# A change to a kernel

A Trainium2 kernel in raw Bass. Each change is traced through the code before it is run; then its result is given, and at the end why.

## The inputs

From the reference program:

~~~python
D_MODEL = 1024
BATCH = 1
SEQ = 128
DEPTH = 1
DEC_BATCH = 1
DEC_SEQ = 512
PAST_LEN = 128
GRID_W = 64
EPS = 1e-6
NEG_BIG = -1e30
MAX_EXP_ARG = 80.0
CHUNK = 32
MIX_W = D_MODEL // 2
H_A = 4
DH_A = MIX_W // H_A
H_B = 4
DK_B = MIX_W // H_B
DV_B = MIX_W // H_B
H_C = 4
DK_C = MIX_W // (2 * H_C)
DV_C = MIX_W // H_C
R_C = 16
GLA_TAU = 16.0
H_D = 4
DH_D = MIX_W // H_D
CONV_W = 4
LRU_C = 8.0
N_BRANCH = 4
MLSTM_F_BIAS = 3.0
N_KEYS = 128
N_EXPERTS = N_KEYS * N_KEYS
PEER_HEADS = 8
PEER_DK = 256
PEER_TOPK = 16
PEER_BLOCK = 128
POS_BASE = 10000.0
N_IN = sum(width for _, width in SEGMENTS)
kernel_name = 'hybrid_bidir_recurrent_peer_diffusion_step'
~~~

The reference program's inputs, by name, type and shape:

~~~text
x_prompt: float32 [1, 128, 1024]
x_sample: float32 [1, 512, 1024]
state_mlstm_C: float32 [1, 1, 2, 4, 128, 128]
state_mlstm_n: float32 [1, 1, 2, 4, 128]
state_mlstm_m: float32 [1, 1, 2, 4]
state_hgrn_S: float32 [1, 1, 2, 4, 128, 128]
state_gla_S: float32 [1, 1, 2, 4, 64, 128]
state_lru_h: float32 [1, 1, 2, 512]
c: float32 [1, 1024]
c_ctx: float32 [1024]
norm1_g: float32 [1, 1024]
norm2_g: float32 [1, 1024]
final_norm_g: float32 [1024]
w_mod: float32 [1, 1024, 6144]
b_mod: float32 [1, 6144]
w_in: float32 [1, 1024, 11312]
b_in: float32 [1, 11312]
w_gla_up: float32 [1, 2, 16, 256]
b_gla_up: float32 [1, 2, 256]
hgrn_lower_bounds: float32 [1, 2, 512]
conv_w: float32 [1, 4, 512]
conv_b: float32 [1, 512]
lru_w_a: float32 [1, 2, 4, 128, 128]
lru_b_a: float32 [1, 2, 512]
lru_w_x: float32 [1, 2, 4, 128, 128]
lru_b_x: float32 [1, 2, 512]
lru_lambda: float32 [1, 2, 512]
w_branch: float32 [1, 4, 512, 1024]
w_out: float32 [1, 1024, 1024]
peer_w_q: float32 [1, 1024, 2048]
peer_sub_keys: float32 [1, 8, 2, 128, 128]
peer_u: float32 [1, 16384, 1024]
peer_v: float32 [1, 16384, 1024]
~~~

## The kernel

This version passes the check below. Parts that the changes do not touch are left out, as marked.

~~~python
from contextlib import ExitStack
import numpy as np
import concourse.bass as bass
from concourse import mybir
F32 = mybir.dt.float32
F32R = mybir.dt.float32r
U32 = mybir.dt.uint32
U8 = mybir.dt.uint8
ALU = mybir.AluOpType
ACT = mybir.ActivationFunctionType
AX = mybir.AxisListType
P = 128
D = 1024
KD = D // P
TS, TP = 512, 128
TOK = TS + TP
NT = TOK // P
W = 512
HEADS = 4
HALF = TOK // 2
# ... lines 21 to 23 left out
NBR = 4
PH = 8
TOPK = 16
NKEY = 128
RING = 4
# ... lines 29 to 41 left out
SLABS = {}
# ... lines 43 to 47 left out
    SLABS[_n] = _at
# ... lines 49 to 68 left out
def build_kernel(nc, x_in, slabs, vec_in, cst_in, lvl_in, wsm_in, rowv_in, up_in, tokb_in, c0_in, s0b_in, s0c_in,
                 lruw_in, sk_in, u_in, v_in, y_out, c_out, n_out, m_out, sb_out, sc_out, h_out, gmap, tmap, xpark):
    with ExitStack() as ctx:
        def sem(name):
            return ctx.enter_context(nc.semaphore(name))
        def sb(name, shape, dt=F32):
            return ctx.enter_context(nc.sbuf_tensor(name, shape, dt))
        ps = ctx.enter_context(nc.psum_tensor("ps", [P, 8, 512], F32))
        def at(name, word, shape, dt=F32):
            return nc.alloc_sbuf_tensor_at(name, shape, dt, offset=at0 + 4 * word)
# ... lines 79 to 161 left out
        r_s = ybr[:].rearrange("p n h t -> p (n h t)").rearrange("p (n g e) -> p n g e", n=NT, g=16)
        rk = Carve(at("routing", 20480, [P, 9104])[:], 9104)
# ... lines 164 to 175 left out
        NOH = 16
# ... lines 177 to 179 left out
        g_stage = at("map_stage", 41104, [P, 2, P, QT])
        g_one = r_c.rearrange("p h c -> p (h c)")
        e_h = at("expert_h", 0, [P, 2, KD, TOK], F32R)
# ... lines 183 to 188 stand in the diff
        e_vraw = at("expert_v", 25600, [P, 4, D])
        e_v = at("expert_v_parts", 29696, [P, 2, 2, 4, D], F32R)
        PARTS = ((0, 0), (1, 0), (0, 1))
# ... lines 192 to 195 left out
        full = [sem(f"psum_full{i}") for i in range(4)]
        free = [sem(f"psum_free{i}") for i in range(4)]
        slab_in = [sem(f"slab_in{i}") for i in range(RING)]
# ... lines 199 to 206 left out
        h_done = sem("h_ready")
# ... lines 208 to 210 left out
        def S(name):
            if name not in names:
                names[name] = sem(name)
            return names[name]
# ... lines 215 to 217 left out
            def next(self, among=(0, 1, 2, 3)):
                s = among[self.r % len(among)]
                self.r += 1
                self.n[s] += 1
                return s, self.n[s]
        def halves(slot):
            return ps[:, 2 * slot:2 * slot + 2, 0:HALF]
        def two(ap):
            return ap.rearrange("p (a b) -> p a b", a=2)
        def bank(slot):
            return ps[:, 2 * slot, :]
# ... lines 229 to 234 stand in the diff
            .rearrange("p (d l t) -> p d l t", d=2, l=len(LEVELS))
        wk = Carve(work, 20750)
# ... lines 237 to 245 left out
        a_v = wk.take(2560).rearrange("p (n c) -> p n c", n=NT)
        a_C0 = wk.take(1024).rearrange("p (d h e) -> p d h e", d=2, h=4)
        a_kT = wk.take(512)
        a_gc = wk.take(40).rearrange("p (d n h) -> p d n h", d=2, n=NT)
# ... lines 250 to 292 left out
        map_slots = {}
        u_sem, t_sem, g_sem = ([sem(f'{n}_in{i}') for i in range(2)] for n in ('expert_u', 'activations', 'map'))
        v_sem = [sem(f'expert_v_in{i}') for i in range(4)]
        t_out = [sem(f'activations_out{i}') for i in range(2)]
        map_out = [sem(f'map_out{i}') for i in range(2)]
# ... lines 298 to 306 left out
        def _(pe):
            sl = Slots()
            def slab_wait(i):
                pe.wait_ge(slab_in[i % RING], 16 * (i // RING + 1))
            def claim(g):
                if g[1] > 1:
                    pe.wait_ge(free[g[0]], g[1] - 1)
            def wide(g, pairs, m=P):
                claim(g)
                for a in range(2):
                    for i, (lhs, rhs) in enumerate(pairs):
                        mm = nc.tensor.matmul(ps[0:m, 2 * g[0] + a, 0:HALF], lhs, rhs[:, a * HALF:(a + 1) * HALF],
                                              start=(i == 0), stop=(i == len(pairs) - 1))
                mm.then_inc(full[g[0]], 1)
            def project(name, base=0, n=None):
                for c in range(n):
                    i = SLABS[name] + (base + c) // 2
                    slab_wait(i)
                    w = slab(i)
                    o = ((base + c) % 2) * P
# ... lines 327 to 332 stand in the diff
                    slab_wait(i)
                    for t in range(NT):
                        g = sl.next()
                        claim(g)
                        for k in range(KD):
                            mm = nc.tensor.matmul(bank(g[0])[:, 0:256], h[:, k, t * P:(t + 1) * P], slab(i)[:, k, :],
                                                  start=(k == 0), stop=(k == KD - 1))
                        mm.then_inc(full[g[0]], 1)
                        slab_last[i] = g
            def norm_sum(base):
                g = sl.next()
                claim(g)
                for k in range(KD):
                    pe.wait_ge(sq_done, base + k + 1)
                    for a in range(2):
                        mm = nc.tensor.matmul(ps[:, 2 * g[0] + a, 0:HALF], ones, sq[:, k, a * HALF:(a + 1) * HALF],
                                              start=(k == 0), stop=(k == KD - 1))
                mm.then_inc(full[g[0]], 1)
# ... lines 351 to 353 left out
            for c in range(2 * MOD1):
                i = SLABS['mod'] + c // 2
                slab_wait(i)
                for k in range(KD):
                    mm = nc.tensor.matmul(bank(g[0])[:, 2 * c:2 * c + 2], slab(i)[:, k, (c % 2) * P:(c % 2) * P + P],
                                          cs[:, k, :], start=(k == 0), stop=(k == KD - 1))
                if c % 2 and c < 2 * MOD1 - 1:
                    mm.then_inc(S("mod_slab_used"), 1)
            mm.then_inc(full[g[0]], 1)
            slab_last[MOD1 - 1] = g
            norm_sum(0)
            pe.wait_ge(h_done, 16)
# ... lines 366 to 377 left out
            for hh in range(4):
                mm = nc.tensor.transpose(bank(g[0])[:, hh * P:(hh + 1) * P], a_k[:, hh, TS:TOK], ident)
            mm.then_inc(full[g[0]], 1)
# ... lines 381 to 383 left out
            for d in range(2):
                for t in range(NT):
                    o = (d * NT + t) * 4
                    mm = nc.tensor.matmul(bank(g[0])[:, o:o + 4], a_rG[:, d, t * P:(t + 1) * P], ident[0:4, 0:4],
                                          start=True, stop=True)
            mm.then_inc(full[g[0]], 1)
            pe.wait_ge(S("a_rows_w"), 1)
            pe.wait_ge(S("a_v_ready"), 2 * NT)
# ... lines 392 to 447 left out
            def gl_core(m, n):
# ... lines 449 to 451 left out
                for c in range(8):
                    i = SLABS[f'mod{n}'] + c // 2
                    slab_wait(i)
# ... lines 455 to 458 left out
                mm.then_inc(full[g[0]], 1)
                t_ = lambda ap, j, t: ap[:, j * TOK + t * P:j * TOK + (t + 1) * P]
                pe.wait_ge(S("g_in"), n + 1)
                for t in range(NT):
                    g = sl.next()
                    claim(g)
                    for hh in range(HEADS):
                        j, r = rows(J, hh)
                        mm = nc.tensor.matmul(head_out(J, g, hh), t_(m['k'], j, t)[r],
                                              t_(m['q'], j, t)[r], start=True, stop=True)
                    mm.then_inc(full[g[0]], 1)
                for li in range(len(LEVELS)):
                    pe.wait_ge(S("g_X"), n * 9 + li + 1)
                    for t in range(NT):
                        g = sl.next()
                        claim(g)
                        for hh in range(HEADS):
                            j, r = rows(J, hh)
                            xt = t_(m['X'][li % 2], j, t)[r]
                            mm = nc.tensor.matmul(head_out(J, g, hh), xt, xt, start=True, stop=True)
                        mm.then_inc(full[g[0]], 1)
# ... lines 480 to 482 left out
                for idx, t in enumerate(tiles_of(d)):
                    gt = sl.next()
                    claim(gt)
                    for j in range(J):
                        mm = nc.tensor.transpose(bank(gt[0])[:, j * P:(j + 1) * P], t_(m['X'][0], j, t), ident)
                    mm.then_inc(full[gt[0]], 1)
# ... lines 489 to 492 left out
                    for hh in range(HEADS):
                        j, r = rows(J, hh)
                        mm = nc.tensor.matmul(head_out(J, g, hh), m['v'][:, t, hh * P:(hh + 1) * P],
                                              m['P'][:, t, place(J, hh) * P:(place(J, hh) + 1) * P], start=True, stop=(t == 4))
                        if t < 4:
                            mm = nc.tensor.matmul(head_out(J, g, hh), m['S'][r, d, j, :],
                                                  t_(m['X'][1], j, t)[r], start=False, stop=True)
                    mm.then_inc(full[g[0]], 1)
                    if idx != 3:
# ... lines 502 to 504 left out
                        for hh in range(HEADS):
                            j, r = rows(J, hh)
                            mm = nc.tensor.matmul(bank(gk[0])[:, hh * P:(hh + 1) * P],
                                                  m['kT'][idx % 2][:, j * P:(j + 1) * P],
                                                  m['v'][:, t, hh * P:(hh + 1) * P], start=True, stop=True)
                        mm.then_inc(full[gk[0]], 1)
# ... lines 511 to 517 left out
            for hh in range(HEADS):
                pe.wait_ge(S("g_sq"), hh + 1)
                wide(sl.next((0, 1)), [(ones, sq[:, hh, :])])
# ... lines 521 to 526 left out
            for d in range(2):
                wide(sl.next(), [(wsm[:, k, 16 + 16 * d:32 + 16 * d], h[:, k, :]) for k in range(KD)], m=16)
            for d in range(2):
                pe.wait_ge(S("c_lr"), 1)
                for j in range(2):
                    wide(sl.next(), [(c_up[:, d, j * P:(j + 1) * P], c_lr[:, d, :])])
                gl_core(mC, 2 + d)
            for hh in range(HEADS):
                pe.wait_ge(S("g_sq"), 4 + hh + 1)
                wide(sl.next((0, 1)), [(ones, sq[:, hh, :])])
            phase(pe, 3)
# ... lines 538 to 543 stand in the diff
                    for w in range(2):
# ... lines 545 to 559 stand in the diff
                    wide(g, [(wb[:, 4 * n + k, :], ybr[:, n, k, :]) for k in range(HEADS)])
                    slab_last[s0 + 2] = g
            def wide2(g, pairs):
                claim(g)
                for o, lo, hi in ((bank(g[0]), 0, TS), (bank2(g[0])[:, 0:TP], TS, TOK)):
                    for i, (lhs, rhs) in enumerate(pairs):
                        mm = nc.tensor.matmul(o, lhs, rhs[:, lo:hi], start=(i == 0), stop=(i == len(pairs) - 1))
                mm.then_inc(full[g[0]], 1)
            for j in range(KD):
                i = SLABS['w_out'] + j // 2
                slab_wait(i)
                g = sl.next()
                pe.wait_ge(S("m_done"), 8)
# ... lines 573 to 579 stand in the diff
                claim(g)
                pe.wait_ge(free[gq[0]], gq[1])
                for t in range(NT):
                    o = bank(g[0])[:, t * P:(t + 1) * P] if t < 4 else bank2(g[0])[:, 0:P]
                    mm = nc.tensor.matmul(o, r_qT[:, hp % 2, t * P:(t + 1) * P], r_sk[:, hp, :], start=True, stop=True)
                mm.then_inc(full[g[0]], 1)
            gq = None
# ... lines 587 to 595 stand in the diff
                gq = g
            score(15, gq)
            for s in (0, 1, 2, 3):
                pe.wait_ge(free[s], sl.n[s])
            base = list(sl.n)
            map_slots['base'] = base
            def first(c, use, r):
# ... lines 603 to 605 left out
                pe.wait_ge(S("u_rest"), c + 1)
                for a in range(2):
                    for i, (wp, dp) in enumerate(PARTS):
                        for k in range(KD):
                            mm = nc.tensor.matmul(ps[:, 2 * s + a, 0:HALF], e_u[:, r, wp, k * P:(k + 1) * P],
# ... lines 611 to 618 stand in the diff
                    pe.wait_ge(S("r_e"), t + 1)
                    pe.wait_ge(free[2], base[2] + 17 * t)
                    for w in range(3):
                        mm = nc.tensor.transpose(bank(2)[:, w * P:(w + 1) * P], r_e[:, w, :], ident)
                    mm.then_inc(full[2], 1)
                with pe.Fori(0, main // 4) as i:
                    for r in range(4):
# ... lines 626 to 628 left out
                        for gi in (2 * r, 2 * r + 1):
# ... lines 630 to 634 left out
                            for n in range(4):
                                o = (4 * gi + n) % NOH
                                mm = nc.tensor.matmul(bank(s)[:, n * P:(n + 1) * P], r_L[:, o, :], r_R[:, o, :],
                                                      start=True, stop=True)
                            mm.then_inc(full[s], 1)
                with pe.Fori(main // 4, (main + tail) // 4) as i:
                    for r in range(4):
                        first(i * 4 + (c0 + r), i * 2 + (c0 // 2 + r // 2), r)
            base = [base[0] + 64, base[1] + 64, base[2] + 17 * NT, base[3] + 16 * NT]
# ... lines 644 to 656 stand in the diff
                                                      e_a[:, r, dp, o:o + HALF],
                                                      start=(c == 0 and i == 0), stop=(c == 3 and i == 2))
                    mm.then_inc(full[s], 1)
            with pe.Fori(0, NB // 2) as i:
# ... lines 661 to 666 left out
        def _(act):
            sl = Slots()
            ch = [0]
            def link(ins):
                ch[0] += 1
                ins.then_inc(ach, 1)
# ... lines 673 to 681 left out
            sl.next()
            def norm_scalar(m, shift):
# ... lines 684 to 689 stand in the diff
                for k in range(KD):
                    for gq, (lo, hi) in enumerate(((0, TS), (TS, TOK))):
# ... lines 692 to 697 stand in the diff
                got(g)
                A(two(a_q[:, c, :]), halves(g[0]), ACT.Identity, bias=V('a_q', c)).then_inc(free[g[0]], 1)
            act.wait_ge(free[g[0]], g[1])
            A(scr[:, 127:128], a_q[:, 0, 0:1], ACT.Copy).then_inc(S("a_q_ready"), 4)
            for c in range(4 + 2 * NT):
# ... lines 703 to 707 left out
            for _ in range(4):
# ... lines 709 to 715 left out
            A(a_kT, bank(g[0]), ACT.Copy).then_inc(free[g[0]], 1)
# ... lines 717 to 719 left out
            for d in range(2):
                ins = A(a_rW[:, d, 0:TS], a_rM[:, d, 0:TS], ACT.Exp, scale=-1.0, bias=rowv[0:4, d:d + 1])
            ins.then_inc(S("a_rows_w"), 1)
# ... lines 723 to 726 left out
            for d in range(2):
                for hh in range(4):
# ... lines 729 to 731 left out
                    A(a_n0, ones, ACT.Copy, scale=V('n0', n)).then_inc(S("a_n0_ready"), 1)
                    sl.next((0, 1))
                    for k, dst in enumerate((a_Mb, a_Fb)):
# ... lines 735 to 738 left out
                        A(two(dst), halves(g[0]), ACT.Copy).then_inc(free[g[0]], 1)
# ... lines 740 to 762 left out
                    A(a_st[:, n, :], bank(g[0])[:, 0:P + 1], ACT.Copy).then_inc(free[g[0]], 1)
# ... lines 764 to 775 left out
            A(scr[:, 126:127], a_gc[:, 0, 0, 0:1], ACT.Copy).then_inc(phase_a, 1)
            phase(act, 1)
            def gl_core(m, n):
# ... lines 779 to 783 left out
                A(modv[:, 2 * MOD1 + 8 * n:2 * MOD1 + 8 * n + 8, :], bank(g[0])[:, 0:16].rearrange("p (m g) -> p m g", g=2),
                  ACT.Copy).then_inc(free[g[0]], 1)
# ... lines 786 to 800 left out
                A(m['dec'], bt[:, :, last], ACT.Exp).then_inc(S("g_EK"), 1)
                for idx, t in enumerate(tiles_of(d)):
# ... lines 803 to 808 left out
                    A(m['kT'][idx % 2], bank(g[0])[:, 0:J * P], ACT.Copy).then_inc(free[g[0]], 1)
# ... lines 810 to 814 left out
            def gl_end(m, k, base):
# ... lines 816 to 827 left out
                A(scr[:, 125 - k:126 - k], ones[:, 0:1], ACT.Copy).then_inc(phase_a, 1)
# ... lines 829 to 839 left out
            def logsig(m, n, z):
                X = m['X']
# ... lines 842 to 844 left out
            for d in range(2):
# ... lines 846 to 858 left out
                for c in range(4):
                    xc = mB['X'][1][:, c * TOK:(c + 1) * TOK]
                    ins = A(xc, xc, ACT.Ln, scale=lbw[:, 16 + 4 * d + c:17 + 4 * d + c], bias=1.0)
                ins.then_inc(S("b_L2"), 1)
# ... lines 863 to 871 left out
            for _ in range(4 + 2 * NT):
# ... lines 873 to 877 left out
            for _ in range(2):
# ... lines 879 to 889 left out
                gl_core(mC, 2 + d)
            gl_end(mC, 1, 4)
# ... lines 892 to 897 stand in the diff
                A(two(d_x[:, c, :]), halves(g[0]), ACT.Identity, bias=V('d_x', c)).then_inc(free[g[0]], 1)
            act.wait_ge(free[g[0]], g[1])
            A(scr[:, 120:121], ones[:, 0:1], ACT.Copy).then_inc(S("d_x"), 1)
            for c in range(4):
                g = sl.next()
                got(g)
                A(two(ybr[:, 3, c, :]), halves(g[0]), ACT.Gelu_apprx_tanh, bias=V('d_g', c)).then_inc(free[g[0]], 1)
# ... lines 905 to 907 left out
            for d in range(2):
                if d:
                    act.wait_ge(S("d_scanned"), 1)
                for hh in range(HEADS):
                    for w, (dst, bias) in enumerate(((d_R, 'lru_b_a'), (d_U, 'lru_b_x'))):
# ... lines 913 to 922 left out
                link(A(scr[:, 118 - d:119 - d], ones[:, 0:1], ACT.Copy))
                for hh in range(HEADS):
                    ins = A(d_R[:, hh, :], d_R[:, hh, :], ACT.Exp, scale=d_spl[:, 4 * d + hh:4 * d + hh + 1])
                ins.then_inc(S("d_a"), 1)
# ... lines 927 to 933 left out
            A(scr[:, 119:120], ones[:, 0:1], ACT.Copy).then_inc(phase_a, 1)
            phase(act, 4)
# ... lines 936 to 941 stand in the diff
                    g = sl.next()
                    got(g)
                    if e >= 2:
# ... lines 945 to 955 stand in the diff
                got(g)
                A(r_s[:, 0:4, hp, :], bank(g[0]).rearrange("p (n e) -> p n e", n=4), ACT.Copy)
                A(r_s[:, 4, hp, :], bank2(g[0])[:, 0:P], ACT.Copy).then_inc(free[g[0]], 1)
                return g
            gs = []
            for hp in range(16):
                g = sl.next()
                got(g)
# ... lines 964 to 979 stand in the diff
                if use is not None:
                    act.wait_ge(full[r % 2], use)
                A(e_u[:, r, 0, :], e_uraw[:, r % 2, :], ACT.Copy).then_inc(S("u_rounded"), 1)
            def gelu(use, sent, r):
                s = r % 2
                act.wait_ge(full[s], use)
                if sent is not None:
                    act.wait_ge(t_out[s], sent)
# ... lines 988 to 1000 left out
            for st, (c0, main, tail) in enumerate(STAGES):
                if st:
# ... lines 1003 to 1009 left out
                    with act.Fori(0, main // 8) as i:
                        for r in range(8):
                            chunk(i * 2, c0 + r // 4 * 4, r % 4)
                            for gi in (2 * r, 2 * r + 1):
# ... lines 1014 to 1016 left out
                                if gi % 8 == 0:
                                    act.wait_ge(map_out[gi // 8], i * 16 + 32 * t)
                                n0 = gi % 8 * 4
                                A(g_stage[:, gi // 8, :, n0:n0 + 4].rearrange("p e n -> p n e"),
                                  bank(s).rearrange("p (n e) -> p n e", n=4), ACT.Copy).then_inc(free[s], 1)
                                if gi % 8 == 7:
                                    act.wait_ge(free[2], i * 8 + (use - base[3] + base[2] + t + 1))
                                    act.wait_ge(free[3], i * 8 + use)
                                    act.dma_start(
                                        mp[:, bass.ds(i * 2 + (4 * t + gi // 8), 1)].rearrange("p o b c n -> p (o b) (c n)"),
                                        g_stage[:, gi // 8].rearrange("p (b c) n -> p b (c n)", c=4))\
                                        .then_inc(map_out[gi // 8], 16)
# ... lines 1029 to 1032 left out
                if st < NT:
                    act.wait_ge(S("r_sub"), st + 1)
                    A(r_t, r_t, ACT.Exp).then_inc(S("r_exp"), 1)
                last = st == NT
                with act.Fori(main // 4, (main + tail) // 4 - last) as i:
                    for r in range(4):
                        chunk(i, c0, r)
                if last:
                    for r in range(4):
                        c = NKEY - 4 + r
# ... lines 1043 to 1045 left out
            base = [base[0] + 64, base[1] + 64, base[2] + 17 * NT, base[3] + 16 * NT]
            def parts(b, use, lot, r):
                act.wait_ge(S("weighted"), b + 1)
                if use is not None:
                    act.wait_ge(full[3], use)
                A(e_a[:, r, 0, :], e_T[:, r, :], ACT.Copy).then_inc(S("a_rounded"), 1)
                for c in range(4):
# ... lines 1053 to 1058 stand in the diff
                    parts(i * 2 + r, i * 4 + (base[3] + 2 * r - 2), i * 32 + (16 * r + 16), r)
            sl.n = [base[s] + 2 * NB for s in range(4)]
# ... lines 1061 to 1071 left out
        def _(dve):
# ... lines 1073 to 1075 left out
            def link(ins):
                ch[0] += 1
                ins.then_inc(vch, 1)
# ... lines 1079 to 1097 left out
            def norm_vector(m, gname, scale_at):
                link(vv.tensor_scalar(amul[:], modv[:, scale_at:scale_at + 8, :], 1.0, D ** 0.5, ALU.add, ALU.mult))
                link(vv.tensor_tensor(amul[:], amul[:], V(gname, 0, 8).unsqueeze(2).to_broadcast([P, 8, 2]), ALU.mult))
                g = sl.next()
                dve.wait_ge(free[g[0]], g[1])
                link(vv.reciprocal(rstd, rstd))
                for k in range(KD):
# ... lines 1105 to 1110 stand in the diff
            for c in range(4):
                g = sl.next()
# ... lines 1113 to 1117 left out
            for c in range(2):
                for t in range(NT):
# ... lines 1120 to 1123 left out
            mark().then_inc(S("a_v_ready"), 2 * NT)
            for c in range(4):
                sl.next()
            for d in range(2):
                for which in range(2):
                    g = sl.next()
                    got(g)
                    vv.tensor_scalar(two((a_rI, a_rF)[which][:, d, :]), ps[0:4, 2 * g[0]:2 * g[0] + 2, 0:HALF],
# ... lines 1132 to 1146 left out
            vv.tensor_tensor(a_rG, a_rI, a_rW, ALU.subtract).then_inc(S("a_rows_g"), 1)
# ... lines 1148 to 1223 left out
            TT, TSC, STT = vv.tensor_tensor, vv.tensor_scalar, vv.scalar_tensor_tensor
            def gl_core(m, n):
# ... lines 1226 to 1238 left out
                def sub(li):
# ... lines 1240 to 1248 left out
                    TT(xv[:, :, past, :], ref, bv[:, :, past, :], ALU.subtract).then_inc(S("g_Z"), 1)
# ... lines 1250 to 1259 left out
                for t in range(NT):
                    g = sl.next()
                    got(g)
                    TT(heads_row(J, m['P'][:, t, :]), heads_psum(J, g), heads_same(J, ident), ALU.mult).then_inc(free[g[0]], 1)
# ... lines 1264 to 1283 left out
                for idx, t in enumerate(tiles_of(d)):
# ... lines 1285 to 1309 left out
                    ins.then_inc(free[g[0]], 1)
# ... lines 1311 to 1321 left out
            TT(lbw[:, 0:8], lb, lb, ALU.subtract).then_inc(S("lb_in"), 1)
# ... lines 1323 to 1341 left out
            for d in range(2):
# ... lines 1343 to 1349 left out
                TT(mB['b'], mB['b'], mB['X'][1], ALU.add).then_inc(S("b_lf"), 1)
# ... lines 1351 to 1406 left out
            for w, o in ((0, -1), (2, 1), (3, 2)):
                for hh in range(HEADS):
                    for lo, hi in ((0, TS), (TS, TOK)):
                        a, b_ = max(lo, lo - o), min(hi, hi - o)
                        ins = STT(out=d_xd[:, hh, a:b_], in0=d_x[:, hh, a + o:b_ + o],
                                  scalar=V('conv_w', 4 * w + hh), in1=d_xd[:, hh, a:b_], op0=ALU.mult, op1=ALU.add)
                link(ins)
            dve.wait_ge(phload, 16 * LOADS['D'])
# ... lines 1415 to 1442 left out
            link(TT(d_H, d_H, d_Q, ALU.add))
            link(TT(ybr[:, 3], ybr[:, 3], d_H, ALU.mult))
# ... lines 1445 to 1447 left out
            for j in range(KD):
                for n in range(NBR):
# ... lines 1450 to 1455 left out
                    TT(two(o_), halves(g[0]), two(m_sg[:, e % 2, :]), ALU.mult).then_inc(free[g[0]], 1)
                    dve.wait_ge(free[g[0]], g[1])
# ... lines 1458 to 1463 stand in the diff
                STT(out=x[:, j, 0:TS], in0=bank(g[0]), scalar=modv[:, 16 + j, 0:1], in1=x[:, j, 0:TS], op0=ALU.mult,
                    op1=ALU.add)
                STT(out=x[:, j, TS:TOK], in0=bank2(g[0])[:, 0:TP], scalar=modv[:, 16 + j, 1:2], in1=x[:, j, TS:TOK],
                    op0=ALU.mult, op1=ALU.add).then_inc(free[g[0]], 1)
                dve.wait_ge(free[g[0]], g[1])
# ... lines 1469 to 1479 stand in the diff
                if q == 0:
                    dve.wait_ge(free[2], base[2] + 17 * t + 1)
                if q >= 4 or t:
                    dve.wait_ge(full[2 + q % 2], group_use(t, q, 4))
                for i in range(4):
                    n = q * 4 + i
                    ins = TSC(r_L[:, n % NOH, :], C('iota'), r_T[:, t % 2, 0, n:n + 1], r_T[:, t % 2, 2, n:n + 1],
                              ALU.is_equal, ALU.mult)
                ins.then_inc(S("r_L"), 1)
# ... lines 1489 to 1494 left out
            for t in range(NT):
                for hp in range(16):
                    top16(r_s[:, t, hp, :], r_v[:, hp, :], r_i[:, hp, :], r_s2[:, 0:P])
                    if t:
                        one_hots(t - 1, hp)
                link(vv.tensor_copy(r_if, r_i))
                vh = r_v.rearrange("p (h s) k -> p h s k", s=2)
                for hh in range(PH):
                    ins = TT(r_c[:, hh, :].rearrange("p (a b) -> p a b", a=TOPK),
# ... lines 1504 to 1512 left out
                TT(r_t, r_t, r_sum[:, 0:8].unsqueeze(2).to_broadcast([P, PH, TOPK]), ALU.subtract).then_inc(S("r_sub"), 1)
# ... lines 1514 to 1524 left out
                for w in range(2):
# ... lines 1526 to 1528 left out
                    for hh in range(PH):
                        o8 = oh[:, hh * 16:(hh + 1) * 16, :]
                        ins = TT(o8, o8, r_if[:, 2 * hh + w, :].unsqueeze(1).to_broadcast([P, 16, 16]), ALU.mult)
                    link(ins)
                    ins = vv.tensor_reduce(r_e[:, w, :], oh, AX.X, ALU.add)
                    if w == 0:
                        link(ins)
                ins.then_inc(S("r_e"), 1)
# ... lines 1537 to 1540 left out
            def weigh(b, lot, r):
# ... lines 1542 to 1547 left out
                TT(e_a[:, r, 1, :], e_T[:, r, :], e_a[:, r, 0, :].bitcast(F32), ALU.subtract).then_inc(S("a_rest"), 1)
            def update(use, r):
                if use is not None:
                    dve.wait_ge(free[3], use + base[3])
                for j in range(KD):
                    s = j % 4
                    dve.wait_ge(full[s], (0 if use is None else use) + (base[s] + j // 4 + 1))
                    for lo, hi, gq in ((0, HALF, 0), (HALF, TS, 0), (TS, TOK, 1)):
                        o = lo // HALF * HALF
                        ins = STT(out=x[:, j, lo:hi], in0=ps[:, 2 * s + lo // HALF, lo - o:hi - o],
                                  scalar=modv[:, 40 + j, gq:gq + 1], in1=x[:, j, lo:hi], op0=ALU.mult, op1=ALU.add)
                    ins.then_inc(free[s], 1)
            weigh(0, 16, 0)
            dve.wait_ge(S("x_back"), 16)
            with dve.Fori(0, NB // 2 - 1) as i:
# ... lines 1563 to 1573 left out
            TSC(amul[:, :, 0], V('normf', 0, 8), D ** 0.5, None, ALU.mult).then_inc(vch, 1)
# ... lines 1575 to 1580 left out
                STT(out=h[:, k, :], in0=x[:, k, :], scalar=amul[:, k, 0:1], in1=rstd, op0=ALU.mult, op1=ALU.mult)\
                    .then_inc(S("y_done"), 1)
        @block.gpsimd
# ... lines 1584 to 1589 stand in the diff
                    .then_inc(S("u_rest"), 1)
            rest_u(0, 0)
            rest_u(1, 1)
            for st, (c0, main, tail) in enumerate(STAGES):
                if st:
                    t = st - 1
                    pool.wait_ge(free[2], base[2] + 17 * t + 1)
                    for r in range(-2, main):
                        if r >= 0:
                            rest_u(c0 + r + 2, (r + 2) % 4)
                        for q in (2 * r + 4, 2 * r + 5) if r < main - 2 else ():
                            if q >= 4 or t:
                                pool.wait_ge(full[2 + q % 2], group_use(t, q, 4))
                            for i in range(4):
                                n = q * 4 + i
                                ins = pt.tensor_scalar(r_R[:, n % NOH, :], C('iota'), r_T[:, t % 2, 1, n:n + 1], None,
                                                       ALU.is_equal)
                            ins.then_inc(S("r_R"), 1)
                else:
                    with pool.Fori(0, main // 4) as i:
                        for r in range(4):
                            rest_u(i * 4 + (c0 + r + 2), (r + 2) % 4)
                last = st == NT
# ... lines 1613 to 1618 left out
            with pool.Fori(0, NB // 2) as i:
                for r in range(2):
                    for c in range(4):
                        pool.wait_ge(S("v_rounded"), i * 8 + (4 * r + c + 1))
                        ins = pt.tensor_tensor(e_v[:, r, 1, c, :], e_vraw[:, c, :], e_v[:, r, 0, c, :].bitcast(F32),
                                               ALU.subtract)
                        ins.then_inc(S(f"v_rest{c}"), 1)
        @block.sync
        def _(sp):
            sp.dma_start(vec[:], vec_in).then_inc(load, 16)
            sp.dma_start(cst[:], cst_in).then_inc(load, 16)
            sp.dma_start(lvl_f, lvl_in).then_inc(load, 16)
            sp.dma_start(wsm, wsm_in).then_inc(load, 16)
            sp.dma_start(rowv, rowv_in).then_inc(load, 16)
            loaded = 0
            for i in range(NSLAB):
                if i >= RING:
                    j = i - RING
                    if j < MOD1 - 1:
                        sp.wait_ge(S("mod_slab_used"), j + 1)
                    elif j in slab_last:
                        s, u = slab_last[j]
# ... lines 1641 to 1646 stand in the diff
            def load_u(c, r):
                sp.dma_start(e_uraw[:, r, :], u_in[bass.ds(c, 1)].rearrange("o p c -> p (o c)")).then_inc(u_sem[r], 16)
            def store_t(c, use, r):
                sp.wait_ge(free[r], use)
                sp.dma_start(tmap[bass.ds(c, 1)].rearrange("o p t -> p (o t)"), e_t[:, r, :]).then_inc(t_out[r], 16)
# ... lines 1652 to 1672 stand in the diff
                    .then_inc(t_sem[r], 16)
                sp.dma_start(e_G[:, r, :], gmap[bass.ds(b, 1)].rearrange("o p q c n -> p (o q c n)"))\
# ... lines 1675 to 1684 stand in the diff
                        sp.wait_ge(S(f"v_rest{c}"), i * 2 + (r + 1))
                        load_v(i * 8 + (4 * r + 4 + c), c)
                    sp.wait_ge(S("a_rest"), i * 2 + (r + 1))
                    load_tg(i * 2 + (r + 2), r)
            for c in range(4):
                sp.wait_ge(S(f"v_rest{c}"), NB - 1)
                load_v(NKEY - 4 + c, c)
            for r in range(RING):
                sp.wait_ge(slab_in[r], 16 * sum(1 for k in range(loaded) if k % RING == r))
            sp.wait_ge(stored, 16 * STORES[0])
# ... lines 1695 to 1697 left out
    I = {k: np.ascontiguousarray(np.asarray(v)) for k, v in inputs.items()}
# ... lines 1699 to 1706 left out
    sl = []
# ... lines 1708 to 1809 left out
~~~

## The check

Each version is built for the chip and then run in the instruction-level simulator with its race detector on. The run must end, and the outputs must be finite and agree with the reference within bounds. A version can fail by a data race, a semaphore race, a deadlock, NaN or inf, wrong values, a read of memory that it has not written, or a refusal by the build. The simulator fills memory that was never written with NaN and refuses most reads of bytes that still belong to an earlier tile. The race detector takes semaphore waits and drains, with what follows from them, as order. Queue order serves between TensorE's matmuls and transposes, except in the row-tile case below; on another engine it does not order a compute instruction's write after an earlier compute instruction's read, whatever the distance. It also counts as data races, when nothing orders them, two engines on one PSUM bank and 32-partition quadrant, reads included; two matmuls from different row tiles of one tiling mode into one bank and quadrant; and two Pool instructions in which different Q7 cores both read or both write the same 16 partitions, the cores being counted from each operand's start partition. A wait on an engine's compute instruction covers its earlier compute instructions. Most reads of SBUF or PSUM bytes last written under another tensor's name are refused, padding included.

## Change 1, to the kernel above

~~~diff
--- before.py
+++ after.py
@@ -183,6 +183,7 @@
         e_u = at("expert_u_parts", 31632, [P, 4, 2, D], F32R)
         e_uraw = at("expert_u", 29584, [P, 2, D])
         e_t = at("activations", 39824, [P, 2, TOK])
+        e_w = at("weight_parts", 45192, [P, 2, 2, D], F32R)
         e_a = at("expert_a_parts", 5120, [P, 2, 2, 4 * TOK], F32R)
         e_T = at("activations_back", 15360, [P, 2, 4 * TOK])
         e_G = at("map_back", 20480, [P, 2, 4 * TOK])
@@ -229,6 +230,10 @@
         def bank2(slot):
             return ps[:, 2 * slot + 1, :]
         slab_last = {}
+        def half_of(m):
+            if m < KD * NBR:
+                return SLABS['merge'] + 3 * (m // NBR) + m % NBR // 2, m % 2 * P
+            return SLABS['w_q'] + (m - KD * NBR) // 2, m % 2 * P
         def slab(i):
             return wring[:, i % RING, :].rearrange("p (k c) -> p k c", k=KD)
         lvl_f = ybr[:, 0].rearrange("p h t -> p (h t)")[:, 0:2 * len(LEVELS) * P]\
@@ -327,6 +332,19 @@
                     g = sl.next()
                     wide(g, [(w[:, k, o:o + P], h[:, k, :]) for k in range(KD)])
                     slab_last[i] = g
+            def wide_parts(g, m, ready=None):
+                claim(g)
+                pe.wait_ge(S("w_rounded"), m + 1)
+                pe.wait_ge(S("w_rest"), m + 1)
+                for a in range(2):
+                    for k in range(KD):
+                        if ready and not a:
+                            ready(k)
+                        for i, (wp, dp) in enumerate(PARTS):
+                            mm = nc.tensor.matmul(ps[:, 2 * g[0] + a, 0:HALF], e_w[:, m % 2, wp, k * P:(k + 1) * P],
+                                                  e_h[:, dp, k, a * HALF:(a + 1) * HALF], start=(k == 0 and i == 0),
+                                                  stop=(k == KD - 1 and i == 2))
+                mm.then_inc(full[g[0]], 1)
             def project_tok(name):
                 for c in range(2):
                     i = SLABS[name] + c
@@ -538,6 +556,7 @@
             sl.r = 0
             project('d_x', 0, 4)
             project('d_g', 0, 4)
+            map_slots['h_read'] = slab_last[SLABS['d_g'] + 1]
             pe.wait_ge(S("d_conv"), 1)
             for d in range(2):
                 for hh in range(HEADS):
@@ -545,15 +564,13 @@
                         wide(sl.next(), [(d_w[:, w, d, hh, :], d_xd[:, hh, :])])
             phase(pe, 4)
             sl.r = 0
+            pe.wait_ge(S("h1_rest"), 1)
             for j in range(KD):
                 s0 = SLABS['merge'] + 3 * j
                 wb = wring[:, (s0 + 2) % RING, :].rearrange("p (k c) -> p k c", k=16)
                 for n in range(NBR):
-                    slab_wait(s0 + n // 2)
-                    wg = slab(s0 + n // 2)
-                    o = (n % 2) * P
-                    g = sl.next()
-                    wide(g, [(wg[:, k, o:o + P], h[:, k, :]) for k in range(KD)])
+                    g = sl.next()
+                    wide_parts(g, 4 * j + n)
                     slab_last[s0 + n // 2] = g
                     slab_wait(s0 + 2)
                     g = sl.next()
@@ -573,7 +590,6 @@
                 wide2(g, [(slab(i)[:, k, (j % 2) * P:(j % 2) * P + P], mrg[:, k, :]) for k in range(KD)])
                 slab_last[i] = g
             norm_sum(8)
-            pe.wait_ge(h_done, 32)
             sl.r = 0
             def score(hp, gq):
                 g = sl.next()
@@ -587,9 +603,8 @@
             pe.wait_ge(phload, 16 * LOADS['sk'])
             for hp in range(16):
                 i = SLABS['w_q'] + hp // 2
-                slab_wait(i)
-                g = sl.next()
-                wide(g, [(slab(i)[:, k, (hp % 2) * P:(hp % 2) * P + P], h[:, k, :]) for k in range(KD)])
+                g = sl.next()
+                wide_parts(g, KD * NBR + hp, None if hp else lambda k: pe.wait_ge(S("h2_rest"), k + 1))
                 slab_last[i] = g
                 if gq:
                     score(hp - 1, gq)
@@ -611,8 +626,6 @@
                                                   e_h[:, dp, k, a * HALF:(a + 1) * HALF], start=(i == 0 and k == 0),
                                                   stop=(i == 2 and k == KD - 1))
                 mm.then_inc(full[s], 1)
-            pe.wait_ge(S("h_rounded"), 1)
-            pe.wait_ge(S("h_rest"), 1)
             for st, (c0, main, tail) in enumerate(STAGES):
                 if st:
                     t = st - 1
@@ -644,13 +657,13 @@
             map_slots['base2'] = base
             def second(b, use, r):
                 pe.wait_ge(S("a_rest"), b + 1)
-                for c in range(4):
-                    pe.wait_ge(S(f"v_rest{c}"), b + 1)
                 for j in range(KD):
                     s = j % 4
                     pe.wait_ge(free[s], use + (base[s] + j // 4))
                     for a in range(2):
                         for c in range(4):
+                            if j == 0 and a == 0:
+                                pe.wait_ge(S(f"v_rest{c}"), b + 1)
                             for i, (wp, dp) in enumerate(PARTS):
                                 o = c * TOK + a * HALF
                                 mm = nc.tensor.matmul(ps[:, 2 * s + a, 0:HALF], e_v[:, r, wp, c, j * P:(j + 1) * P],
@@ -684,6 +697,7 @@
                 for k in range(KD):
                     act.wait_ge(x_ready, 8 * m + k + 1)
                     A(sq[:, k, :], x[:, k, :], ACT.Square).then_inc(sq_done, 1)
+                act.dma_start(xpark, x[:]).then_inc(S("x_parked"), 16)
                 g = sl.next()
                 got(g)
                 A(two(rstd), halves(g[0]), ACT.Sqrt, bias=cepsD).then_inc(free[g[0]], 1)
@@ -692,6 +706,20 @@
                         act.wait_ge(hm_done, 16 * m + 2 * k + gq + 1)
                         A(h[:, k, lo:hi], h[:, k, lo:hi], ACT.Identity, bias=modv[:, shift + k, gq:gq + 1])\
                             .then_inc(h_done, 1)
+                    if m and k:
+                        round_h2(k - 1)
+                if m:
+                    round_h2(KD - 1)
+            def round_h2(k):
+                if k == 0:
+                    act.wait_ge(S("x_parked"), 32)
+                act.wait_ge(h_done, 16 + 2 * k + 2)
+                A(e_h[:, 0, k, :], h[:, k, :], ACT.Copy).then_inc(S("h2_rounded"), 1)
+            def round_w(m):
+                i, o = half_of(m)
+                act.wait_ge(slab_in[i % RING], 16 * (i // RING + 1))
+                A(e_w[:, m % 2, 0, :].rearrange("p (k c) -> p k c", k=KD), slab(i)[:, :, o:o + P], ACT.Copy)\
+                    .then_inc(S("w_rounded"), 1)
             norm_scalar(0, 0)
             for c in range(4):
                 g = sl.next()
@@ -892,6 +920,11 @@
             phase(act, 3)
             sl.r = 0
             act.dma_start(d_w, lruw_in).then_inc(phload, 16)
+            act.wait_ge(S("x_parked"), 16)
+            act.wait_ge(h_done, 16)
+            for k in range(KD):
+                ins = A(e_h[:, 0, k, :], h[:, k, :], ACT.Copy)
+            ins.then_inc(S("h1_rounded"), 1)
             for c in range(4):
                 g = sl.next()
                 got(g)
@@ -936,6 +969,8 @@
             sl.r = 0
             act.dma_start(r_sk, sk_in).then_inc(phload, 16)
             gp = []
+            round_w(0)
+            round_w(1)
             for j in range(KD):
                 for n in range(NBR):
                     e = 4 * j + n
@@ -945,11 +980,14 @@
                         act.wait_ge(free[gp[-2][0]], gp[-2][1])
                     A(two(m_sg[:, e % 2, :]), halves(g[0]), ACT.Sigmoid, bias=V('gates', n * KD + j))\
                         .then_inc(free[g[0]], 1)
+                    if e + 2 < KD * NBR:
+                        round_w(e + 2)
                     gp.append(sl.next())
             for j in range(KD):
                 sl.next()
+            round_w(KD * NBR)
+            round_w(KD * NBR + 1)
             norm_scalar(1, 24)
-            act.dma_start(xpark, x[:]).then_inc(S("x_parked"), 16)
             sl.r = 0
             def score(hp):
                 g = sl.next()
@@ -964,16 +1002,13 @@
                 if hp >= 2:
                     act.wait_ge(full[gs[hp - 2][0]], gs[hp - 2][1])
                 A(two(r_qT[:, hp % 2, :]), halves(g[0]), ACT.Copy).then_inc(free[g[0]], 1)
+                if hp < 14:
+                    round_w(KD * NBR + hp + 2)
                 if hp:
                     gs.append(score(hp - 1))
             g = score(15)
             act.wait_ge(free[g[0]], g[1])
             A(scr[:, 121:122], ones[:, 0:1], ACT.Copy).then_inc(S("r_scores"), 1)
-            act.wait_ge(S("x_parked"), 16)
-            act.wait_ge(h_done, 32)
-            for k in range(KD):
-                ins = A(e_h[:, 0, k, :], h[:, k, :], ACT.Copy)
-            ins.then_inc(S("h_rounded"), 1)
             base = list(sl.n)
             def round_u(lot, use, r):
                 act.wait_ge(u_sem[r % 2], lot)
@@ -1053,6 +1088,8 @@
                     act.wait_ge(v_sem[c], lot)
                     A(e_v[:, r, 0, c, :], e_vraw[:, c, :], ACT.Copy).then_inc(S("v_rounded"), 1)
             parts(0, None, 16, 0)
+            for r in range(2):
+                act.wait_ge(t_out[r], 16 * NKEY // 2)
             parts(1, None, 32, 1)
             with act.Fori(1, NB // 2) as i:
                 for r in range(2):
@@ -1105,6 +1142,10 @@
                     for gq, (lo, hi) in enumerate(((0, TS), (TS, TOK))):
                         vv.scalar_tensor_tensor(out=h[:, k, lo:hi], in0=x[:, k, lo:hi], scalar=amul[:, k, gq:gq + 1],
                                                 in1=rstd[:, lo:hi], op0=ALU.mult, op1=ALU.mult).then_inc(hm_done, 1)
+                for k in range(KD if m else 0):
+                    dve.wait_ge(S("h2_rounded"), k + 1)
+                    vv.tensor_tensor(e_h[:, 1, k, :], h[:, k, :], e_h[:, 0, k, :].bitcast(F32), ALU.subtract)\
+                        .then_inc(S("h2_rest"), 1)
             norm_vector(0, 'norm1', 8)
             for c in range(4):
                 sl.next()
@@ -1458,6 +1499,7 @@
                     if n:
                         link(TT(mrg[:, j, :], mrg[:, j, :], m_tmp, ALU.add))
                 mark().then_inc(S("m_done"), 1)
+            dve.wait_ge(S("x_for_update"), 16)
             for j in range(KD):
                 g = sl.next()
                 got(g)
@@ -1469,11 +1511,9 @@
                 mark().then_inc(x_ready, 1)
             norm_vector(1, 'norm2', 32)
             sl.r = 0
-            gl = [sl.next() for _ in range(32)]
+            for _ in range(32):
+                sl.next()
             base = list(sl.n)
-            dve.wait_ge(full[gl[29][0]], gl[29][1])
-            dve.wait_ge(S("h_rounded"), 1)
-            TT(e_h[:, 1], h[:], e_h[:, 0].bitcast(F32), ALU.subtract).then_inc(S("h_rest"), 1)
             dve.wait_ge(S("r_scores"), 1)
             NEG = -3.0e38
             def one_hots(t, q):
@@ -1584,6 +1624,15 @@
         def _(pool):
             base = map_slots['base']
             pt = nc.gpsimd
+            pool.wait_ge(S("h1_rounded"), 1)
+            pool.wait_ge(full[map_slots['h_read'][0]], map_slots['h_read'][1])
+            pt.tensor_tensor(e_h[:, 1], h[:], e_h[:, 0].bitcast(F32), ALU.subtract).then_inc(S("h1_rest"), 1)
+            for m in range(KD * NBR + 16):
+                i, o = half_of(m)
+                pool.wait_ge(S("w_rounded"), m + 1)
+                pt.tensor_tensor(e_w[:, m % 2, 1, :].rearrange("p (k c) -> p k c", k=KD), slab(i)[:, :, o:o + P],
+                                 e_w[:, m % 2, 0, :].bitcast(F32).rearrange("p (k c) -> p k c", k=KD), ALU.subtract)\
+                    .then_inc(S("w_rest"), 1)
             def rest_u(c, r):
                 pool.wait_ge(S("u_rounded"), c + 1)
                 pt.tensor_tensor(e_u[:, r, 1, :], e_uraw[:, r % 2, :], e_u[:, r, 0, :].bitcast(F32), ALU.subtract)\
@@ -1641,6 +1690,8 @@
                         sp.wait_ge(full[s], u)
                     else:
                         break
+                    if j == SLABS['merge'] + 22:
+                        sp.dma_start(x[:], xpark).then_inc(S("x_for_update"), 16)
                 sp.dma_start(wring[:, i % RING, :], slabs[i]).then_inc(slab_in[i % RING], 16)
                 loaded += 1
             base = map_slots['base']
@@ -1652,21 +1703,6 @@
             sp.wait_ge(h_done, 32)
             load_u(0, 0)
             load_u(1, 1)
-            with sp.Fori(0, NKEY // 2 - 1) as i:
-                for r in range(2):
-                    sp.wait_ge(S("u_rest"), i * 2 + (r + 1))
-                    load_u(i * 2 + (r + 2), r)
-                    store_t(i * 2 + r, i + (base[r] + 1), r)
-            for r in range(2):
-                store_t(NKEY - 2 + r, base[r] + NKEY // 2, r)
-            base = map_slots['base2']
-            for s in range(4):
-                sp.wait_ge(full[s], base[s])
-                sp.wait_ge(free[s], base[s])
-            for r in range(2):
-                sp.wait_ge(t_out[r], 16 * NKEY // 2)
-                sp.wait_ge(map_out[r], 16 * 2 * NT)
-            sp.dma_start(x[:], xpark).then_inc(S("x_back"), 16)
             def load_tg(b, r):
                 sp.dma_start(e_T[:, r, :].rearrange("p (c t) -> p c t", c=4),
                              tmap.rearrange("(b c) p t -> b p c t", c=4)[bass.ds(b, 1)].rearrange("o p c t -> p (o c) t"))\
@@ -1675,10 +1711,37 @@
                     .then_inc(g_sem[r], 16)
             def load_v(c, r):
                 sp.dma_start(e_vraw[:, r, :], v_in[bass.ds(c, 1)].rearrange("o p d -> p (o d)")).then_inc(v_sem[r], 16)
-            for b in range(2):
-                load_tg(b, b)
-                for c in range(4 if b == 0 else 0):
-                    load_v(c, c)
+            EARLY = 2
+            with sp.Fori(0, NKEY // 2 - 1 - EARLY) as i:
+                for r in range(2):
+                    sp.wait_ge(S("u_rest"), i * 2 + (r + 1))
+                    load_u(i * 2 + (r + 2), r)
+                    store_t(i * 2 + r, i + (base[r] + 1), r)
+            last = map_slots['base2']
+            for s in (2, 3):
+                sp.wait_ge(full[s], last[s])
+                sp.wait_ge(free[s], last[s])
+            for r in range(2):
+                sp.wait_ge(map_out[r], 16 * 2 * NT)
+                sp.wait_ge(t_out[r], 16 * 4)
+            load_tg(0, 0)
+            for c in range(3):
+                load_v(c, c)
+            for c in range(NKEY - 2 - 2 * EARLY, NKEY - 2):
+                sp.wait_ge(S("u_rest"), c + 1)
+                load_u(c + 2, c % 2)
+                store_t(c, base[c % 2] + c // 2 + 1, c % 2)
+            for r in range(2):
+                store_t(NKEY - 2 + r, base[r] + NKEY // 2, r)
+            base = map_slots['base2']
+            for s in range(2):
+                sp.wait_ge(full[s], base[s])
+                sp.wait_ge(free[s], base[s])
+            load_v(3, 3)
+            load_tg(1, 1)
+            sp.dma_start(x[:], xpark).then_inc(S("x_back"), 16)
+            for r in range(2):
+                sp.wait_ge(t_out[r], 16 * NKEY // 2)
             with sp.Fori(0, NB // 2 - 1) as i:
                 for r in range(2):
                     for c in range(4):
~~~

### Trace

1. Hunks in diff order.
- `e_w` at word 45192, [P,2,2,D] F32R, 4096 words, ending at 49288.
- `half_of(m)` maps 32 gate halves and 16 `w_q` halves to slab and column.
- PE: `wide_parts` reads `e_w` and `e_h`, waiting on `w_rounded` and `w_rest`. `h_read` is recorded. Gates wait for `h1_rest`, q projections for `h2_rest`. `h_done` 32, `h_rounded` and `h_rest` waits go. `v_rest` waits move inside the first accumulation.
- ACT: x is parked in each `norm_scalar`; `round_h2`, `round_w` and the phase-3 `h1_rounded` are added; `t_out` waits precede `parts(1)`.
- DVE: `h2_rest`, a wait on `x_for_update`, removal of the old whole-tensor remainder.
- Pool: `h1_rest` and 48 `w_rest` subtractions.
- SP: reload of x in the slab loop; experts' tail split by `EARLY = 2`.

2. Aliasing of `e_h`. `e_h` covers words 0 to 10240. The old ACT code waited for `x_parked` before writing part 0, and the old DVE code waited for q projection 15 (slot list entry 29) before writing part 1. This fits x under part 0 and h under part 1, though the allocation lines are left out. Under that reading both halves are checked below.

3. First use of part 0. Can ACT overwrite x too early? It waits for `x_parked` 16 and `h_done` 16. Each `h_done` follows a `hm_done` from DVE, so DVE's reads of x are complete. ACT's own Square reads precede its `h_done` increments, and the wait on those covers them. Closed.

4. First use of part 1. Pool runs `e_h[:, 1] = h - e_h[:, 0]`, possibly in place over h. It waits for `h1_rounded` (ACT's reads of h) and for `full` of `h_read`, the last `d_g` projection. Later PE work in D reads `d_xd`, not h. PE waits for `h1_rest` before the gates. Closed.

5. Weight halves. m=0 and 1 give slab merge+0, columns 0 and 128; m=2,3 give merge+1; m=4 gives merge+3; m=31 gives merge+22, column 128; m=32 gives `w_q`+0. These match the old indices. `e_w[:, 0]` for m=2 is written after ACT has `got(g)` for gate 0, whose matmuls waited for Pool's `w_rest` 1. So both the PE and the Pool reads of the old half are over. A middle trip, m=18 after e=16, is alike. For q, `round_w(34)` follows the copy of hp=0, and `round_w(47)` follows hp=13.

6. Slab reload. SP waits for `full` at `slab_last[j]`. The PE group behind it waited for `w_rounded` and `w_rest` of the slab's second half, so ACT and Pool reads are covered too. Could the early `round_w` hang? At e=2 ACT needs slab merge+3, which needs the slab before merge freed, from the preceding work. At e=6 it needs merge+6, which needs merge+2 freed by the j=0 products, earlier in PE order. `round_w(32)` needs the `w_q` slab 0, in the ring place of the first `w_out` slab; that one is freed by PE and DVE without ACT's norm. No cycle.

7. Reload of x. At `j == SLABS['merge'] + 22` SP has waited for gate 31, so all PE reads of `e_h` for the gates are complete; Pool's read was before `h1_rest`. DVE waits for `x_for_update` 16 before updating x, so the values are the parked ones under the name x. xpark's first write reached 16 before `h1_rounded`, which this chain includes.

8. Second park. ACT issues it after `x_ready` 16, which follows the DVE wait on the reload, so the DRAM rewrite is after the DRAM read. The first DMA had already been waited for at 16, so 32 can only mean both have landed. The Trainium skill's DMA page warns about two transfers in flight on one semaphore; here they are never together.

9. `round_h2(k)`. It waits for `x_parked` 32 at k=0 and `h_done` 16+2k+2: 18 at k=0, 32 at k=7. The chunk of x was read by DVE for `hm_done`, by ACT's Square and by the DMA; all are covered. DVE then waits for `h2_rounded` k+1 and writes part 1 over h[k]. ACT's read of h[k] is over, and PE no longer reads h. PE's `ready(k)` waits for `h2_rest` k+1 before its first use; half a=1 comes after all eight. The expert matmuls inherit that, which replaces the removed waits. Before norm 2 writes h over the old part 1, DVE had met the products issued after gate 31. Closed.

10. Space for `e_w`. It ends at 49288, under `g_stage`'s end 41104+8192 = 49296 (32 chunk columns from `gi % 8 * 4`), so the limit is respected. Whether words 45192 to 49288 are free of `wring`, `mrg`, `sq` and `r_qT` rests on omitted lines. Against `g_stage` the later writes follow ACT's `full` for q 15.

11. SP tail counts. The Fori has 64-1-2 = 61 trips: stores 0..121, loads up to 123. The unrolled part covers c=122..125, loads 124..127, stores with `base + c//2 + 1` (62, 62, 63, 63); 126 and 127 use base+64. All 128 are covered.

12. Can SP hang at `last` for slots 2 and 3? It holds back loads 124 on. The last stage's main chunks, rounding two ahead, must stop by 121. `STAGES` is left out. ACT's last loop ends at `(main+tail)//4 - last`, so tail is at least 4. With tail 4, main would end at 123 and hang; with 8 it ends at 119. The printed lines do not settle it, but tail 4 would leave that loop empty.

13. Early loads. `load_tg(0,0)` fills 15360..17920 and 20480..23040: `r_s` and routing. The last groups' `full` follows DVE's and Pool's one-hots and their reads. `map_out` 160 = 16*2*5 covers gmap. `t_out` 64 per slot means chunks 0..7 stored, enough for b=0 and b=1; ACT's `t_out` wait before reusing `e_t` keeps those stores apart. `load_v` 0..2 ends at 28672, below `e_uraw` at 29584. Slot 3 reaches 29696 and overlaps it by 112 words, yet it is issued only after `full` and `free` of slots 0 and 1.

14. Do `parts(0)` writes hit live expert data? `e_a[:,0]` is over `e_h` part 1, but ACT has passed gelu for all 128 chunks, hence their `full`. `e_v[:,0]` is 29696..37888, clear of `e_t`. `e_v[:,1]` is 37888..46080, over `e_t`, which DMA may still read; the new `t_out` waits at 1024 precede it. `g_stage` there is drained by SP's `map_out` wait before the `v_sem` loads.

15. PE `second`: matmul c=0 may start before `v_rest3`, but each c waits before its first read, at j=0, a=0. `v_rest3` needs `load_v(3,3)`, which needs only gelu's frees, so there is no cycle. `x_back` follows slots 0 and 1, the last readers of `e_h`.

16. Weighing. No fault follows from printed lines. The riskiest access is the reuse of x and h storage as `e_h`, closed by the `slab_last` wait at merge+22, `x_for_update` and `h2_rounded`. Residual risk lies in where `e_w` falls and in the last stage's tail. The forecast is that it passes.

Verdict before the run: it passes the check (chance of passing: 77 in 100).

### Result

The version passed the check.

## Why change 1 passed

A near version failed with a data race:

~~~text
RaceCondition: Single-core race (core 0)
WRITE(expert_v_59) without proper synchronization with prior op READ(expert_u_53) which is Pool instruction #818, but this WRITE is only synchronized with Pool instructions through #817. The current op is SDMA packets on HWDGE queue of SP (qSPDynamicHW) engines 0,1,2,3,4,5,6,7,8,9,10,11,12,13,14,15 (#345 on engine 0).
Prior Instruction I-17796 :  PL TensorTensor wait:S[u_rounded]>=R[Pool_tmp_17793] out=[dt.float32r@expert_u_parts_52_set+5120:[[8192, 128], [1, 1024]]] in=[dt.float32@expert_u_53_set:[[2048, 128], [1, 1024]], dt.float32@expert_u_parts_52_set+4096:[[8192, 128], [1, 1024]]] op=AluOpType.subtract  update:S[u_rest]++1
[cut]
~~~

From that version to this one:

~~~diff
--- before.py
+++ after.py
@@ -1726,5 +1726,5 @@
                 sp.wait_ge(t_out[r], 16 * 4)
             load_tg(0, 0)
-            for c in range(4):
+            for c in range(3):
                 load_v(c, c)
             for c in range(NKEY - 2 - 2 * EARLY, NKEY - 2):
@@ -1738,4 +1738,5 @@
                 sp.wait_ge(full[s], base[s])
                 sp.wait_ge(free[s], base[s])
+            load_v(3, 3)
             load_tg(1, 1)
             sp.dma_start(x[:], xpark).then_inc(S("x_back"), 16)
~~~

The version holds although it starts the second phase's loads while expert-u chunks are still being processed. The tightest place is the seam between two raw buffers. `e_vraw` starts at word 25600 and its four 1024-word slots end at 29696. `e_uraw` starts at 29584, so v slot 3 (28672 to 29696) shares 112 words with u slot 0.

When the early loads begin, SP's last `u_rest` wait has reached 122, which covers chunks up to 121. Chunk 122 uses u slot 0, and Pool may still be reading it. The passing order loads only v slots 0 to 2 there, ending at 28672. `load_v(3, 3)` comes after the `full` and `free` waits on PSUM slots 0 and 1. Those follow PE's `u_rest` waits for every chunk.

The near version used `for c in range(4)` early. Its message names a WRITE of `expert_v_59` against Pool's READ of `expert_u_53`, ordered only through Pool #817 while the read is #818. The input `expert_u_53_set` without an offset is u slot 0; that #818 is chunk 122 is likely, not printed. The deciding rule comes from the message and the stated check: a DMA write needs a semaphore path from another engine's earlier compute read of the same bytes. The words come from the code.

On a chip. No chip run of this version is shown, and a pass in the simulator leaves that open.

The trace in hindsight. The forecast was right. Step 13 decided it: it found the 112-word overlap and the `full` and `free` waits before `load_v(3, 3)`; the near version has the same waits but issues that load ahead of them. One false step: step 15 says `load_v(3,3)` "needs only gelu's frees"; SP must also pass `full` of slots 0 and 1, `map_out`, `t_out` and `u_rest` up to 126 first. Steps 2, 10 and 12 rested on left-out lines: where x and h lie, the neighbours and size of `g_stage`, and `STAGES`. The pass settles in the simulator that `e_w` does not collide and that the last stage does not hang at the `last` waits.

To carry over. When loads for a next phase are moved ahead of a running phase's tail, compute each slot's first and last word against the live buffers, and check that the issuing queue's last wait covers the final reader of any slot that overlaps, even by a few words.
